# A change to a kernel

A Trainium2 kernel in raw Bass for eight cores. Each change is traced through the code before it is run; then its result is given, and at the end why.

## The inputs

From the reference program:

~~~python
D_MODEL = 1024
BATCH = 8
SEQ = 2048
DEPTH = 1
ATTN_HEADS = 8
QK_NOPE_DIM = 64
QK_ROPE_DIM = 32
QK_HEAD_DIM = QK_NOPE_DIM + QK_ROPE_DIM
V_HEAD_DIM = 64
Q_LORA_RANK = D_MODEL // 4
KV_LORA_RANK = D_MODEL // 8
ROPE_THETA = 10000.0
Q_BLOCK = 128
ATTN_WIDTH = ATTN_HEADS * V_HEAD_DIM
SSM_HEADS = 8
SSM_HEAD_DIM = 64
SSM_INNER = SSM_HEADS * SSM_HEAD_DIM
SSM_GROUPS = 2
SSM_STATE = 128
SSM_CONV = 5
SSM_CHUNK = 128
SSM_CONV_CH = SSM_INNER + 2 * SSM_GROUPS * SSM_STATE
D_MIX = ATTN_WIDTH + SSM_INNER
D_FF = 4 * D_MODEL
EPS = 1e-6
IN_SPLITS = (Q_LORA_RANK, KV_LORA_RANK, QK_ROPE_DIM, SSM_INNER, SSM_CONV_CH, 2 * SSM_HEADS)
IN_WIDTH = Q_LORA_RANK + KV_LORA_RANK + QK_ROPE_DIM + SSM_INNER + SSM_CONV_CH + 2 * SSM_HEADS
def setup_inputs(seed: int = 0) -> dict:
    key = jax.random.key(seed)
    ks = jax.random.split(key, 24)
    f32 = jnp.float32
    def nrm(k, shape, fan_in):
        return jax.random.normal(k, shape, f32) * (fan_in ** -0.5)
    def gain(k, shape):
        return 1.0 + 0.02 * jax.random.normal(k, shape, f32)
    x = jax.random.normal(ks[0], (BATCH, SEQ, D_MODEL), f32)
    positions = (jnp.arange(SEQ, dtype=jnp.int32)[None, :]
                 + jax.random.randint(ks[1], (BATCH, 1), 0, 4096, dtype=jnp.int32))
    a_log_fwd = jnp.log(jax.random.uniform(ks[13], (DEPTH, SSM_HEADS), f32, 1.0, 16.0))
    a_log_bwd = jnp.log(jax.random.uniform(ks[14], (DEPTH, SSM_HEADS), f32, 1.0, 16.0))
    def dt_bias(k):
        dt = jnp.exp(jax.random.uniform(k, (DEPTH, SSM_HEADS), f32, np.log(1e-3), np.log(1e-1)))
        return dt + jnp.log(-jnp.expm1(-dt))
    return {
        'x': x,
        'positions': positions,
        'ln_mix_g': gain(ks[2], (DEPTH, D_MODEL)),
        'w_in': nrm(ks[3], (DEPTH, D_MODEL, IN_WIDTH), D_MODEL),
        'q_a_norm_g': gain(ks[4], (DEPTH, Q_LORA_RANK)),
        'w_uq': nrm(ks[5], (DEPTH, Q_LORA_RANK, ATTN_HEADS * QK_HEAD_DIM), Q_LORA_RANK),
        'kv_a_norm_g': gain(ks[6], (DEPTH, KV_LORA_RANK)),
        'w_ukv': nrm(ks[7], (DEPTH, KV_LORA_RANK, ATTN_HEADS * (QK_NOPE_DIM + V_HEAD_DIM)), KV_LORA_RANK),
        'q_norm_g': gain(ks[8], (DEPTH, QK_HEAD_DIM)),
        'k_norm_g': gain(ks[9], (DEPTH, QK_HEAD_DIM)),
        'attn_out_norm_g': gain(ks[10], (DEPTH, ATTN_WIDTH)),
        'conv_w': nrm(ks[11], (DEPTH, SSM_CONV, 1, SSM_CONV_CH), SSM_CONV),
        'conv_b': 0.02 * jax.random.normal(ks[12], (DEPTH, SSM_CONV_CH), f32),
        'a_log_fwd': a_log_fwd,
        'a_log_bwd': a_log_bwd,
        'dt_bias_fwd': dt_bias(ks[15]),
        'dt_bias_bwd': dt_bias(ks[16]),
        'd_skip': gain(ks[17], (DEPTH, SSM_HEADS)),
        'ssm_norm_g': gain(ks[18], (DEPTH, SSM_INNER)),
        'w_out': nrm(ks[19], (DEPTH, D_MIX, D_MODEL), D_MIX),
        'ln_mlp_g': gain(ks[20], (DEPTH, D_MODEL)),
        'w_mlp_up': nrm(ks[21], (DEPTH, D_MODEL, D_FF), D_MODEL),
        'w_mlp_down': nrm(ks[22], (DEPTH, D_FF, D_MODEL), D_FF),
    }
~~~

## The kernel

This version passes the check below. Parts that the changes do not touch are left out, as marked.

~~~python
import math
from contextlib import ExitStack
import numpy as np
import concourse.bass as bass
import concourse.mybir as mybir
from concourse.bass_utils import run_bass_kernel_spmd
F32 = mybir.dt.float32
BF16 = mybir.dt.bfloat16
I32 = mybir.dt.int32
AF = mybir.ActivationFunctionType
ALU = mybir.AluOpType
AX = mybir.AxisListType
S = 2048
D = 1024
NT = 16
EPS = 1e-6
IN_W = 1968
C_LNMIX, C_LNMLP, C_QA, C_KVA, C_GK, C_GQ, C_GATT, C_GSSM, C_CONVB, C_CONVW, NCOL = 0, 8, 16, 18, 19, 20, 21, 29, 33, 41, 81
B_DTB, B_ALOG, B_DSKIP, B_GQR, B_GKR, B_INVF, NBC = 0, 16, 32, 40, 72, 104, 120
NEG = -30000.0
MAGIC = 12582912.0
TWO_PI = 2.0 * math.pi
C1 = 6.28125
C2 = TWO_PI - C1
def build_nc():
    nc = bass.Bass("TRN2", target_bir_lowering=False)
    x_d = nc.dram_tensor("x", [S, D], F32, kind="ExternalInput").ap()
    pos_d = nc.dram_tensor("pos", [128, NT], I32, kind="ExternalInput").ap()
    pcol_d = nc.dram_tensor("pcol", [128, NCOL], F32, kind="ExternalInput").ap()
    pbc_d = nc.dram_tensor("pbc", [128, NBC], F32, kind="ExternalInput").ap()
    w_in_d = nc.dram_tensor("w_in", [D, IN_W], F32, kind="ExternalInput").ap()
    w_uq_d = nc.dram_tensor("w_uq", [256, 768], F32, kind="ExternalInput").ap()
    w_ukv_d = nc.dram_tensor("w_ukv", [128, 1024], F32, kind="ExternalInput").ap()
    w_out_d = nc.dram_tensor("w_out", [D, D], F32, kind="ExternalInput").ap()
    w_up_d = nc.dram_tensor("w_up", [D, 4096], F32, kind="ExternalInput").ap()
    w_dn_d = nc.dram_tensor("w_dn", [4096, D], F32, kind="ExternalInput").ap()
    out_d = nc.dram_tensor("out", [S, D], F32, kind="ExternalOutput").ap()
    T, A, V, G, Y = nc.tensor, nc.scalar, nc.vector, nc.gpsimd, nc.sync
    with ExitStack() as es:
        sem = lambda name: es.enter_context(nc.semaphore(name))
        sb = lambda name, shape, dt=F32: es.enter_context(nc.sbuf_tensor("s_" + name, shape, dt))
        s_a, s_v, s_g = sem("a_own"), sem("v_own"), sem("g_own")
        own = {"a": 0, "v": 0, "g": 0}
        def a_then(ins):
            own["a"] += 1
            ins.then_inc(s_a, 1)
            A.wait_ge(s_a, own["a"])
        def v_then(ins):
            own["v"] += 1
            ins.then_inc(s_v, 1)
            V.wait_ge(s_v, own["v"])
        def g_then(ins):
            own["g"] += 1
            ins.then_inc(s_g, 1)
            G.wait_ge(s_g, own["g"])
        def bc(ap, n, axis, shape):
            return ap.unsqueeze(axis).to_broadcast(shape)
        pcol = sb("pcol", [128, NCOL])
        pbc = sb("pbc", [128, NBC])
        posi = sb("posi", [128, NT], I32)
        ident_f = sb("ident_f", [128, 128])
        ident_b = sb("ident_b", [128, 128], BF16)
        ones_b = sb("ones_b", [128, 128], BF16)
        ones_f = sb("ones_f", [128, 128])
# ... lines 65 to 67 left out
        d_par, g_const = sem("d_par"), sem("g_const")
        Y.dma_start(out=pcol[:], in_=pcol_d).then_inc(d_par, 16)
        Y.dma_start(out=pbc[:], in_=pbc_d).then_inc(d_par, 16)
        Y.dma_start(out=posi[:], in_=pos_d).then_inc(d_par, 16)
        PAR = 48
        g_then(G.memset(ident_f[:], 1.0))
        g_then(G.affine_select(out=ident_f[:], in_=ident_f[:], pattern=[[1, 128]], compare_op=ALU.is_equal,
                               fill=0.0, base=0, channel_multiplier=-1))
        G.tensor_copy(ident_b[:], ident_f[:]).then_inc(g_const, 1)
        G.memset(ones_b[:], 1.0).then_inc(g_const, 1)
        G.memset(ones_f[:], 1.0).then_inc(g_const, 1)
        G.memset(epsb[:], EPS).then_inc(g_const, 1)
        CONST = 4
        def tk(t):
            return slice(t * 128, (t + 1) * 128)
        v_QT, a_KT, v_mixE, d_modd = sem("v_QT"), sem("a_KT"), sem("v_mixE"), sem("d_modd")
        with ExitStack() as ph:
            sbp = lambda name, shape, dt=F32: ph.enter_context(nc.sbuf_tensor("s_" + name, shape, dt))
            QT = sbp("QT", [96, 8, S], BF16)
            KT = sbp("KT", [96, 8, S], BF16)
            Vt = sbp("Vt", [128, NT, 8, 65], BF16)
            sincos = sbp("sincos", [128, 2, NT, 16])
            with ExitStack() as ph2:
                sb2 = lambda name, shape, dt=F32: ph2.enter_context(nc.sbuf_tensor("s_" + name, shape, dt))
                ps2 = lambda name, shape, dt=F32: ph2.enter_context(nc.psum_tensor("p_" + name, shape, dt))
                posf = sb2("posf", [128, NT])
                ang = sb2("ang", [128, 2, NT, 16])
                kk = sb2("kk", [128, 2, NT, 16])
                r1 = sb2("r1", [128, 2, NT, 16])
                wA = sb2("wA", [128, 8, 416], BF16)
                wuq = sb2("wuq", [128, 2, 768], BF16)
# ... lines 99 to 134 left out
                def pool_loads():
                    for dc in range(8):
                        G.dma_start(out=wA[:, dc, :], in_=w_in_d[dc * 128:(dc + 1) * 128, 0:416]).then_inc(d_wA, 16)
                    G.dma_start(out=wuq[:], in_=w_uq_d.rearrange("(c p) n -> p c n", p=128)).then_inc(d_wq, 16)
                    G.dma_start(out=wukv[:], in_=w_ukv_d).then_inc(d_wq, 16)
                    for t in range(NT):
                        G.memset(Vt[:, t, :, 64:65], 1.0).then_inc(g_ones, 1)
                def sp1():
                    for t in range(NT):
                        if t >= 3:
                            Y.wait_ge(a_xn, t - 2)
                        Y.dma_start(out=xt[t % 3][:], in_=x_d[tk(t), :]).then_inc(d_x[t % 3], 16)
                def dve_rope():
                    V.wait_ge(d_par, PAR)
                    v_then(V.tensor_copy(posf[:], posi[:]))
                    v_then(V.tensor_tensor(ang[:, 0], bc(pbc[:, B_INVF:B_INVF + 16], NT, 1, [128, NT, 16]),
                                           bc(posf[:], 16, 2, [128, NT, 16]), ALU.mult))
                    v_then(V.tensor_scalar(ang[:, 1], ang[:, 0], math.pi / 2, None, ALU.add))
                    v_then(V.tensor_scalar(kk[:], ang[:], 1.0 / TWO_PI, MAGIC, ALU.mult, ALU.add))
                    v_then(V.tensor_scalar(kk[:], kk[:], MAGIC, None, ALU.subtract))
                    v_then(V.scalar_tensor_tensor(r1[:], kk[:], -C1, ang[:], ALU.mult, ALU.add))
                    v_then(V.scalar_tensor_tensor(r1[:], kk[:], -C2, r1[:], ALU.mult, ALU.add))
                    V.tensor_scalar(r1[:], r1[:], math.pi, -math.pi, ALU.min, ALU.max).then_inc(v_rope, 1)
                    V.tensor_copy(gmix[:], bc(pcol[:, C_LNMIX:C_LNMIX + 8], 128, 2, [128, 8, 128])).then_inc(v_rope, 1)
                def pe1():
                    T.wait_ge(g_const, CONST)
                    for step in range(NT + 9):
                        t = step - 9
                        if 0 <= t < NT:
# ... lines 164 to 168 left out
                            for h in range(8):
                                ins = T.transpose(ps_t2[0:96, h * 128:(h + 1) * 128], Ktm[i2][:, h, :], ident_b[:])
                            ins.then_inc(p_Kt, 1)
                            T.wait_ge(v_Qn, t + 1)
                            T.wait_ge(g_Qr, t + 1)
                            T.wait_ge(a_cT, min(NT, t + 3))
                            for h in range(8):
                                ins = T.transpose(ps_t[0:96, h * 128:(h + 1) * 128], Qtm[i2][:, h, :], ident_b[:])
                            ins.then_inc(p_Qt, 1)
                        t = step - 6
                        if 0 <= t < NT:
# ... lines 180 to 184 left out
                            for c in range(3):
                                ins = T.transpose(ps_t[:, c * 128:(c + 1) * 128], cn[t % 2][:, c * 128:(c + 1) * 128], ident_b[:])
                            ins.then_inc(p_cT, 1)
                        t = step - 4
                        if 0 <= t < NT:
# ... lines 190 to 192 left out
                            else:
                                T.wait_ge(v_kpe, t)
                            for dc in range(8):
                                ins = T.matmul(psA[:, 0:416], lhsT=hT[:, dc, tk(t)], rhs=wA[:, dc, :], start=dc == 0, stop=dc == 7)
                            ins.then_inc(p_A, 1)
                        t = step - 2
                        if 0 <= t < NT:
                            T.wait_ge(a_xn, t + 1)
                            if t > 0:
                                T.wait_ge(v_hT, t)
                            for dc in range(8):
                                ins = T.transpose(ps_trh[:, dc * 128:(dc + 1) * 128], xn[t % 2][:, dc * 128:(dc + 1) * 128], ident_b[:])
                            ins.then_inc(p_trh, 1)
                        t = step - 7
# ... lines 207 to 224 left out
                def act1():
                    A.wait_ge(v_rope, 1)
                    A.activation(sincos[:], r1[:], AF.Sin).then_inc(a_rope, 1)
                    A.wait_ge(g_const, CONST)
                    for step in range(NT + 9):
                        t = step - 9
                        if 0 <= t < NT:
                            A.wait_ge(p_Kt, t + 1)
                            A.mul(KT[:, :, tk(t)], ps_t2[0:96, :].rearrange("p (h k) -> p h k", k=128), pcol[0:96, C_GK:C_GK + 1]).then_inc(a_KT, 1)
                        t = step - 8
                        if 0 <= t < NT:
                            kv3 = psKV[:].rearrange("p (h d) -> p h d", d=128)
                            A.wait_ge(p_KV, t + 1)
                            if t > 0:
                                A.wait_ge(v_rk, t)
                                A.wait_ge(v_rq, t)
                            A.activation(scr[:, 0:512].rearrange("p (h d) -> p h d", d=64), kv3[:, :, 0:64], AF.Square).then_inc(a_sk, 1)
                            A.activation(scrq[:, 0:768], psQ[:, 0:768], AF.Square).then_inc(a_sq, 1)
                            A.copy(Vt[:, t, :, 0:64], kv3[:, :, 64:128]).then_inc(a_V, 1)
                            A.wait_ge(v_rk, t + 1)
                            A.activation(ssh[:, 1, :], ssh[:, 0, :], AF.Sqrt, bias=epsb[:, 0:1], scale=1.0 / 96)
                            A.wait_ge(v_rq, t + 1)
                            A.activation(ssh[:, 3, :], ssh[:, 2, :], AF.Sqrt, bias=epsb[:, 0:1], scale=1.0 / 96).then_inc(a_rk, 1)
                        t = step - 6
                        if 0 <= t < NT:
                            r4 = t % 4
                            A.wait_ge(p_cT, t + 1)
                            if t >= 4:
                                A.wait_ge(p_KV, t - 3)
                            for c in range(2):
                                A.mul(cqT[:, c, tk(r4)], ps_t[:, c * 128:(c + 1) * 128], pcol[:, C_QA + c:C_QA + c + 1])
                            A.mul(ckvT[:, tk(r4)], ps_t[:, 256:384], pcol[:, C_KVA:C_KVA + 1]).then_inc(a_cT, 1)
                        t = step - 5
                        if 0 <= t < NT:
                            S_ = st[:, t, :]
                            A.wait_ge(p_A, t + 1)
                            A.activation(scrb[:, 0:256], psA[:, 0:256], AF.Square, accum_out=S_[:, 0:1])
                            A.activation(scrb[:, 256:384], psA[:, 256:384], AF.Square, accum_out=S_[:, 1:2])
                            a_then(A.activation(scrb[:, 384:416], psA[:, 384:416], AF.Square, accum_out=S_[:, 2:3]))
                            A.activation(S_[:, 3:4], S_[:, 0:1], AF.Sqrt, bias=epsb[:, 0:1], scale=1.0 / 256)
                            A.activation(S_[:, 4:5], S_[:, 1:2], AF.Sqrt, bias=epsb[:, 0:1], scale=1.0 / 128).then_inc(a_st, 1)
                        t = step - 1
                        if 0 <= t < NT:
                            A.wait_ge(v_rs, t + 1)
                            if t >= 2:
                                A.wait_ge(p_trh, t - 1)
                            A.mul(xn[t % 2][:], xt[t % 3][:], ssx[:, t, 1:2]).then_inc(a_xn, 1)
                        t = step
                        if 0 <= t < NT:
                            A.wait_ge(d_x[t % 3], 16 * (t // 3 + 1))
                            a_then(A.activation(sq_scr[:], xt[t % 3][:], AF.Square, accum_out=ssx[:, t, 0:1]))
                            A.activation(ssx[:, t, 1:2], ssx[:, t, 0:1], AF.Sqrt, bias=epsb[:, 0:1], scale=1.0 / D).then_inc(a_ss, 1)
                def dve1():
                    dve_rope()
                    for step in range(NT + 9):
                        t = step - 9
                        if 0 <= t < NT:
                            V.wait_ge(p_Qt, t + 1)
                            V.tensor_scalar(QT[:, :, tk(t)], ps_t[0:96, :].rearrange("p (h k) -> p h k", k=128), pcol[0:96, C_GQ:C_GQ + 1], None,
                                            ALU.mult).then_inc(v_QT, 1)
                        t = step - 8
                        if 0 <= t < NT:
                            i2 = t % 2
                            q3 = psQ[:, 0:768].rearrange("p (h d) -> p h d", d=96)
                            kv3 = psKV[:].rearrange("p (h d) -> p h d", d=128)
                            rk, rq = ssh[:, 1, :], ssh[:, 3, :]
                            V.wait_ge(a_sk, t + 1)
                            if t > 0:
                                V.wait_ge(a_rk, t)
                            v_then(V.tensor_reduce(ssh[:, 0, :], scr[:, 0:512].rearrange("p (h d) -> p h d", d=64), AX.X, ALU.add))
                            V.tensor_scalar(ssh[:, 0, :], ssh[:, 0, :], st[:, t, 2:3], None, ALU.add).then_inc(v_rk, 1)
                            V.wait_ge(a_sq, t + 1)
                            V.tensor_reduce(ssh[:, 2, :], scrq[:, 0:768].rearrange("p (h d) -> p h d", d=96), AX.X, ALU.add).then_inc(v_rq, 1)
                            V.wait_ge(a_rk, t + 1)
                            if t > 0:
                                V.wait_ge(g_Kr, t)
                                V.wait_ge(g_Qr, t)
                            V.reciprocal(ssh[:, 1, :], ssh[:, 1, :])
                            v_then(V.reciprocal(ssh[:, 3, :], ssh[:, 3, :]))
                            V.tensor_tensor(qn[:], q3, bc(rq, 96, 2, [128, 8, 96]), ALU.mult).then_inc(v_qn, 1)
                            V.wait_ge(a_V, t + 1)
                            if t >= 2:
                                V.wait_ge(p_Qt, t - 1)
                            V.tensor_tensor(Ktm[i2][:, :, 0:64], kv3[:, :, 0:64], bc(rk, 64, 2, [128, 8, 64]), ALU.mult).then_inc(v_Kn, 1)
                            V.wait_ge(v_qn, t + 1)
                            V.tensor_copy(Qtm[i2][:, :, 0:64], qn[:, :, 0:64]).then_inc(v_Qn, 1)
                        t = step - 5
                        if 0 <= t < NT:
                            S_ = st[:, t, :]
                            V.wait_ge(a_st, t + 1)
                            v_then(V.reciprocal(S_[:, 5:7], S_[:, 3:5]))
                            if t >= 2:
                                V.wait_ge(p_cT, t - 1)
                            V.tensor_scalar(cn[t % 2][:, 0:256], psA[:, 0:256], S_[:, 5:6], None, ALU.mult)
                            V.tensor_scalar(cn[t % 2][:, 256:384], psA[:, 256:384], S_[:, 6:7], None, ALU.mult).then_inc(v_cn, 1)
                            V.tensor_tensor(kpe[:, t, :], psA[:, 384:416], pbc[:, B_GKR:B_GKR + 32], ALU.mult).then_inc(v_kpe, 1)
                        t = step - 3
                        if 0 <= t < NT:
                            V.wait_ge(p_trh, t + 1)
                            if t == 0:
                                V.wait_ge(v_rope, 2)
                            V.tensor_tensor(hT[:, :, tk(t)], ps_trh[:].rearrange("p (c k) -> p c k", k=128), gmix[:], ALU.mult).then_inc(v_hT, 1)
                        t = step
                        if 0 <= t < NT:
                            V.wait_ge(a_ss, t + 1)
                            V.reciprocal(ssx[:, t, 1:2], ssx[:, t, 1:2]).then_inc(v_rs, 1)
                def pool1():
                    pool_loads()
                    G.wait_ge(a_rope, 1)
                    for step in range(NT + 9):
                        t = step - 8
                        if 0 <= t < NT:
                            i2 = t % 2
                            rk = ssh[:, 1, :]
                            cs4 = bc(sincos[:, :, t, :], 8, 2, [128, 2, 8, 16])
                            G.wait_ge(v_qn, t + 1)
                            G.wait_ge(g_kpr, t + 1)
                            if t >= 2:
                                G.wait_ge(p_Qt, t - 1)
                            G.tensor_tensor(Ktm[i2][:, :, 64:96], bc(kpr[:, t, :], 8, 1, [128, 8, 32]), bc(rk, 32, 2, [128, 8, 32]),
                                            ALU.mult).then_inc(g_Kr, 1)
                            if t > 0:
                                G.wait_ge(g_Qr, t)
                            g_then(G.tensor_tensor(qr[:], qn[:, :, 64:96], bc(pbc[:, B_GQR:B_GQR + 32], 8, 1, [128, 8, 32]), ALU.mult))
                            G.tensor_tensor(qtmp[:, 0:2], bc(qr[:, :, 0:16], 2, 1, [128, 2, 8, 16]), cs4, ALU.mult)
                            g_then(G.tensor_tensor(qtmp[:, 2:4], bc(qr[:, :, 16:32], 2, 1, [128, 2, 8, 16]), cs4, ALU.mult))
                            G.tensor_tensor(Qtm[i2][:, :, 64:80], qtmp[:, 1], qtmp[:, 2], ALU.subtract)
                            G.tensor_tensor(Qtm[i2][:, :, 80:96], qtmp[:, 3], qtmp[:, 0], ALU.add).then_inc(g_Qr, 1)
                        t = step - 5
                        if 0 <= t < NT:
                            kp = kpe[:, t, :]
                            cs2 = sincos[:, :, t, :]
                            G.wait_ge(v_kpe, t + 1)
                            if t > 0:
                                G.wait_ge(g_kpr, t)
                            G.tensor_tensor(ktmp[:, 0:2, :], bc(kp[:, 0:16], 2, 1, [128, 2, 16]), cs2, ALU.mult)
                            g_then(G.tensor_tensor(ktmp[:, 2:4, :], bc(kp[:, 16:32], 2, 1, [128, 2, 16]), cs2, ALU.mult))
                            G.tensor_tensor(kpr[:, t, 0:16], ktmp[:, 1, :], ktmp[:, 2, :], ALU.subtract)
                            G.tensor_tensor(kpr[:, t, 16:32], ktmp[:, 3, :], ktmp[:, 0, :], ALU.add).then_inc(g_kpr, 1)
                pool1()
                sp1()
                pe1()
                act1()
                dve1()
            with ExitStack() as ph3:
                sb3 = lambda name, shape, dt=F32: ph3.enter_context(nc.sbuf_tensor("s_" + name, shape, dt))
                ps3 = lambda name, shape, dt=F32: ph3.enter_context(nc.psum_tensor("p_" + name, shape, dt))
                NPL, NPT = 4, 6
                ps_l = [ps3(f"ps_l{i}", [128, 512]) for i in range(NPL)]
                ps_o = [ps3(f"ps_o{i}", [65, 512]) for i in range(2)]
                ps_d = ps3("ps_d", [64, 512])
                ps_s = ps3("ps_s", [64, 512])
                PT = [sb3(f"PT{i}", [128, 512], BF16) for i in range(NPT)]
                osb = [sb3(f"osb{i}", [65, 512]) for i in range(2)]
                rden = sb3("rden", [64, 512])
                att = sb3("att", [64, 8, 512])
                sqa = sb3("sqa", [64, 8, 512], BF16)
                rstd_a = sb3("rstd_a", [64, 512])
                modd = sb3("modd", [64, 4, 512], BF16)
                dh = sb3("dh", [65, 2, 512], BF16)
# ... lines 385 to 389 left out
                N_IT = 4 * 8 * NT
                STEPS = N_IT + 32
                def at(step, first, every, n):
                    k, r = divmod(step - first, every)
                    return k if r == 0 and 0 <= k < n else None
                def qsl(qc):
                    return slice(qc * 512, (qc + 1) * 512)
                def split(i):
                    return i // 128, i // 16 % 8, i % 16
# ... lines 399 to 431 left out
                def act2():
                    A.wait_ge(v_QT, NT)
                    for step in range(STEPS):
                        i = step - 1
                        if 0 <= i < N_IT:
                            A.wait_ge(p_L, i + 1)
                            if i >= NPT:
                                A.wait_ge(p_PV, i - NPT + 1)
                            A.activation(PT[i % NPT][:], ps_l[i % NPL][:], AF.Exp, scale=scale).then_inc(a_E, 1)
                        qc = at(step, 154, 128, 4)
                        if qc is not None:
                            A.wait_ge(p_s, qc + 1)
                            if qc > 0:
                                A.wait_ge(v_mixE, qc)
                            a_then(A.activation(rstd_a[:], ps_s[:], AF.Ln, bias=epsb[0:64, 0:1], scale=1.0 / 512))
                            A.activation(rstd_a[:], rstd_a[:], AF.Exp, scale=-0.5).then_inc(a_rs, 1)
                def dve2():
                    V.wait_ge(a_KT, NT)
                    for step in range(STEPS):
                        hh = at(step, 19, 16, 32)
                        if hh is not None:
                            V.wait_ge(p_PV, 16 * (hh + 1))
                            V.tensor_copy(osb[hh % 2][:], ps_o[hh % 2][:]).then_inc(v_osb, 1)
                        hh = at(step, 20, 16, 32)
                        if hh is not None:
                            o64 = osb[hh % 2][64:65, :]
                            V.wait_ge(v_osb, hh + 1)
                            if hh > 0:
                                V.wait_ge(p_d, hh)
                            v_then(V.tensor_copy(dh[64:65, 0, :], o64))
                            v_then(V.tensor_copy(dtmp[64:65, :], dh[64:65, 0, :]))
                            V.tensor_tensor(dh[64:65, 1, :], o64, dtmp[64:65, :], ALU.subtract).then_inc(v_dh, 1)
                        hh = at(step, 28, 16, 32)
                        if hh is not None:
                            h = hh % 8
                            V.wait_ge(p_d, hh + 1)
                            V.reciprocal(rden[:], ps_d[:]).then_inc(v_rden, 1)
                            V.wait_ge(v_rden, hh + 1)
                            if hh >= 8:
                                V.wait_ge(g_sqa, hh - 7)
                            V.tensor_tensor(att[:, h, :], osb[hh % 2][0:64, :], rden[:], ALU.mult).then_inc(v_att, 1)
                        qc = at(step, 154, 128, 4)
                        if qc is not None:
                            V.wait_ge(a_rs, qc + 1)
                            if qc > 0:
                                V.wait_ge(d_modd, 16 * qc)
                            for h in range(1, 8, 2):
                                ins = V.scalar_tensor_tensor(modd[:, h // 2, :], att[:, h, :], pcol[0:64, C_GATT + h:C_GATT + h + 1], rstd_a[:],
                                                             ALU.mult, ALU.mult)
                            ins.then_inc(v_modd, 1)
                            for h in range(0, 8, 2):
                                ins = V.scalar_tensor_tensor(mixA[0:64, h // 2, qsl(qc)], att[:, h, :], pcol[0:64, C_GATT + h:C_GATT + h + 1],
                                                             rstd_a[:], ALU.mult, ALU.mult)
                            ins.then_inc(v_mixE, 1)
                def pool2():
                    G.wait_ge(v_QT, NT)
                    G.wait_ge(a_KT, NT)
                    for hh in range(32):
                        h, qc = hh % 8, hh // 8
                        G.wait_ge(v_att, hh + 1)
                        if qc > 0:
                            G.wait_ge(p_s, qc)
                        G.tensor_tensor(sqa[:, h, :], att[:, h, :], att[:, h, :], ALU.mult).then_inc(g_sqa, 1)
                def sp2():
                    for qc in range(4):
                        Y.wait_ge(v_modd, qc + 1)
                        Y.dma_start(out=mixA[64:128, :, qsl(qc)], in_=modd[:]).then_inc(d_modd, 16)
                pe2()
                act2()
                dve2()
                pool2()
                sp2()
        mixS = sb("mixS", [128, 4, S], BF16)
        wo = sb("wo", [128, 8, D], BF16)
        d_wo, v_mixS = sem("d_wo"), sem("v_mixS")
        with ExitStack() as phS:
            sbS = lambda name, shape, dt=F32: phS.enter_context(nc.sbuf_tensor("s_" + name, shape, dt))
            zact = sbS("zact", [128, NT, 512], BF16)
            xbcT = sbS("xbcT", [128, 8, S], BF16)
            xs_tm = sbS("xs_tm", [128, NT, 512], BF16)
            B_tm = sbS("B_tm", [128, NT, 256], BF16)
            dtsb = sbS("dtsb", [128, 2, NT, 8])
            Tm = sbS("Tm", [128, 2, 128])
            nmask = sbS("nmask", [128, 2, 128], BF16)
            dskipI = sbS("dskipI", [128, 8, 128], BF16)
            gssm = sbS("gssm", [128, 4, 128])
            a_bc = sbS("a_bc", [128, 16])
            g_ssd, v_set, a_abc = sem("g_ssd"), sem("v_set"), sem("a_abc")
            a_dt, a_c, v_tr, a_z = sem("a_dt"), sem("a_c"), sem("v_tr"), sem("a_z")
            g_pad = sem("g_pad")
            with ExitStack() as ph4:
                sb4 = lambda name, shape, dt=F32: ph4.enter_context(nc.sbuf_tensor("s_" + name, shape, dt))
                ps4 = lambda name, shape, dt=F32: ph4.enter_context(nc.psum_tensor("p_" + name, shape, dt))
                wB = sb4("wB", [128, 8, 1552], BF16)
                diag = sb4("diag", [128, 5, 8, 128], BF16)
                raw = [sb4(f"raw{i}", [128, S + 4], BF16) for i in range(2)]
                dtx = sb4("dtx", [128, NT, 16])
                psZ = [ps4(f"psZ{i}", [128, 512]) for i in range(2)]
                psDT = ps4("psDT", [128, 512])
                psX = [ps4(f"psX{i}", [128, 512]) for i in range(2)]
                psC = [ps4(f"psC{i}", [128, 512]) for i in range(2)]
                ps_tr4 = ps4("ps_tr4", [128, 1024], BF16)
                d_wBz, d_wBd, d_wBx = sem("d_wBz"), sem("d_wBd"), sem("d_wBx")
                v_diag, p_z, p_dt, v_dt = sem("v_diag"), sem("p_z"), sem("p_dt"), sem("v_dt")
                p_x, v_raw, p_c, p_t4 = sem("p_x"), sem("v_raw"), sem("p_c"), sem("p_t4")
                def pool3():
                    G.wait_ge(v_mixE, 4)
                    G.wait_ge(d_modd, 64)
                    for dc in range(8):
                        G.dma_start(out=wB[:, dc, 0:512], in_=w_in_d[dc * 128:(dc + 1) * 128, 416:928]).then_inc(d_wBz, 16)
                    G.dma_start(out=wB[:, :, 1536:1552], in_=w_in_d[:, 1952:1968].rearrange("(c p) n -> p c n", p=128)).then_inc(d_wBd, 16)
                    for dc in range(8):
                        G.dma_start(out=wB[:, dc, 512:1536], in_=w_in_d[dc * 128:(dc + 1) * 128, 928:1952]).then_inc(d_wBx, 16)
                    for i in range(2):
                        G.memset(raw[i][:, 0:2], 0.0)
                        G.memset(raw[i][:, S + 2:S + 4], 0.0).then_inc(g_pad, 1)
                    g_then(G.memset(Tm[:], 1.0))
                    G.affine_select(out=Tm[:, 0, :], in_=Tm[:, 0, :], pattern=[[1, 128]], compare_op=ALU.is_ge,
                                    fill=0.0, base=0, channel_multiplier=-1).then_inc(g_ssd, 1)
                    G.affine_select(out=Tm[:, 1, :], in_=Tm[:, 1, :], pattern=[[-1, 128]], compare_op=ALU.is_ge,
                                    fill=0.0, base=0, channel_multiplier=1).then_inc(g_ssd, 1)
                    g_then(G.memset(nmask[:], 0.0))
                    G.affine_select(out=nmask[:, 0, :], in_=nmask[:, 0, :], pattern=[[1, 128]], compare_op=ALU.is_ge,
                                    fill=NEG, base=0, channel_multiplier=-1).then_inc(g_ssd, 1)
                    G.affine_select(out=nmask[:, 1, :], in_=nmask[:, 1, :], pattern=[[-1, 128]], compare_op=ALU.is_ge,
                                    fill=NEG, base=0, channel_multiplier=1).then_inc(g_ssd, 1)
                    for h in range(8):
                        G.tensor_scalar(dskipI[:, h, :], ident_b[:], pbc[:, B_DSKIP + h:B_DSKIP + h + 1], None, ALU.mult).then_inc(g_ssd, 1)
                SSDC = 12
                def pe3():
                    T.wait_ge(v_mixE, 4)
                    for t in range(NT):
                        if t == 0:
                            T.wait_ge(d_wBz, 128)
                        if t >= 2:
                            T.wait_ge(a_z, t - 1)
                        for dc in range(8):
                            ins = T.matmul(psZ[t % 2][:], lhsT=hT[:, dc, tk(t)], rhs=wB[:, dc, 0:512], start=dc == 0, stop=dc == 7)
                        ins.then_inc(p_z, 1)
                    for t in range(NT):
                        if t == 0:
                            T.wait_ge(d_wBd, 16)
                        else:
                            T.wait_ge(v_dt, t)
                        for dc in range(8):
                            ins = T.matmul(psDT[:, 0:16], lhsT=hT[:, dc, tk(t)], rhs=wB[:, dc, 1536:1552], start=dc == 0, stop=dc == 7)
                        ins.then_inc(p_dt, 1)
                    T.wait_ge(d_wBx, 128)
                    T.wait_ge(v_diag, 1)
                    for step in range(10):
                        cc = step - 2
                        if 0 <= cc < 6:
                            for half in range(2):
                                T.wait_ge(a_c, 4 * cc + 2 * half + 2)
                                if 2 * cc + half > 0:
                                    T.wait_ge(v_tr, 2 * cc + half)
                                for tl in range(8):
                                    ins = T.transpose(ps_tr4[:, tk(tl)], xbcT[:, cc, tk(half * 8 + tl)], ident_b[:])
                                ins.then_inc(p_t4, 1)
                        cc = step - 1
                        if 0 <= cc < 8:
                            rw = raw[cc % 2]
                            for j in range(4):
                                n = 4 * cc + j
                                if j == 0:
                                    T.wait_ge(v_raw, 4 * cc + 4)
                                    T.wait_ge(g_pad, 2)
                                if n >= 2:
                                    T.wait_ge(a_c, n - 1)
                                for k in range(5):
                                    ins = T.matmul(psC[n % 2][:], lhsT=diag[:, k, cc, :], rhs=rw[:, j * 512 + k:j * 512 + k + 512], start=k == 0, stop=k == 4)
                                ins.then_inc(p_c, 1)
                        cc = step
                        if 0 <= cc < 8:
                            for j in range(4):
                                n = 4 * cc + j
                                if n >= 2:
                                    T.wait_ge(v_raw, n - 1)
                                for dc in range(8):
                                    ins = T.matmul(psX[n % 2][:], lhsT=wB[:, dc, 512 + cc * 128:512 + (cc + 1) * 128],
                                                   rhs=hT[:, dc, j * 512:(j + 1) * 512], start=dc == 0, stop=dc == 7)
                                ins.then_inc(p_x, 1)
                def act3():
                    A.wait_ge(v_mixE, 4)
                    A.wait_ge(d_modd, 64)
                    a_then(A.activation(a_bc[:], pbc[:, B_ALOG:B_ALOG + 16], AF.Exp))
                    A.mul(a_bc[:], a_bc[:], -1.0).then_inc(a_abc, 1)
                    for t in range(NT):
                        A.wait_ge(p_z, t + 1)
                        A.activation(zact[:, t, :], psZ[t % 2][:], AF.Silu).then_inc(a_z, 1)
                    A.wait_ge(v_dt, NT)
                    a_then(A.activation(dtx[:], dtx[:], AF.Exp))
                    A.activation(dtsb[:].rearrange("p d c h -> p c d h"), dtx[:].rearrange("p c (d h) -> p c d h", h=8), AF.Ln, bias=1.0).then_inc(a_dt, 1)
                    for cc in range(8):
                        for j in range(4):
                            n = 4 * cc + j
                            A.wait_ge(p_c, n + 1)
                            A.activation(xbcT[:, cc, j * 512:(j + 1) * 512], psC[n % 2][:], AF.Silu, bias=pcol[:, C_CONVB + cc:C_CONVB + cc + 1]).then_inc(a_c, 1)
                def dve3():
                    V.wait_ge(d_modd, 64)
                    V.tensor_copy(gssm[:], bc(pcol[:, C_GSSM:C_GSSM + 4], 128, 2, [128, 4, 128])).then_inc(v_diag, 1)
                    V.tensor_tensor(diag[:].rearrange("p k c n -> p (k c) n"), bc(ident_b[:], 40, 1, [128, 40, 128]),
                                    bc(pcol[:, C_CONVW:C_CONVW + 40], 128, 2, [128, 40, 128]), ALU.mult).then_inc(v_diag, 1)
                    for t in range(NT):
                        V.wait_ge(p_dt, t + 1)
                        V.tensor_tensor(dtx[:, t, :], psDT[:, 0:16], pbc[:, B_DTB:B_DTB + 16], ALU.add).then_inc(v_dt, 1)
                    V.wait_ge(g_pad, 2)
                    for step in range(10):
                        cc = step - 2
                        if 0 <= cc < 6:
                            for half in range(2):
                                V.wait_ge(p_t4, 2 * cc + half + 1)
                                src = ps_tr4[:].rearrange("p (t k) -> p t k", k=128)
                                if cc < 4:
                                    V.tensor_copy(xs_tm[:, half * 8:(half + 1) * 8, tk(cc)], src).then_inc(v_tr, 1)
                                else:
                                    V.tensor_copy(B_tm[:, half * 8:(half + 1) * 8, tk(cc - 4)], src).then_inc(v_tr, 1)
                        cc = step
                        if 0 <= cc < 8:
                            for j in range(4):
                                n = 4 * cc + j
                                V.wait_ge(p_x, n + 1)
                                if cc >= 2 and j == 0:
                                    V.wait_ge(p_c, 4 * (cc - 1))
                                V.tensor_copy(raw[cc % 2][:, 2 + j * 512:2 + (j + 1) * 512], psX[n % 2][:]).then_inc(v_raw, 1)
                pool3()
                pe3()
                act3()
                dve3()
            with ExitStack() as ph5:
                sb5 = lambda name, shape, dt=F32: ph5.enter_context(nc.sbuf_tensor("s_" + name, shape, dt))
                ps5 = lambda name, shape, dt=F32: ph5.enter_context(nc.psum_tensor("p_" + name, shape, dt))
                da = sb5("da", [128, 2, NT, 8])
                acs = sb5("acs", [128, 2, NT, 8])
                negu = sb5("negu", [128, 2, NT, 8])
                eacs = sb5("eacs", [128, 2, NT, 8])
                wsb = sb5("wsb", [128, 2, NT, 8])
                cdec = sb5("cdec", [128, 2, NT, 8])
                tmp5 = sb5("tmp5", [128, 256])
                ypart = hT[:].bitcast(F32).rearrange("p a (b c) -> p (a b) c", c=512)
                state = [sb5(f"state{d_}", [128, 512]) for d_ in range(2)]
                prevbf = [sb5(f"prevbf{d_}", [128, 512], BF16) for d_ in range(2)]
                Et = [sb5(f"Et{i}", [128, 8, 128], BF16) for i in range(2)]
                Mt = [sb5(f"Mt{i}", [128, 8, 128], BF16) for i in range(2)]
                xsw = [sb5(f"xsw{i}", [128, 512], BF16) for i in range(2)]
# ... lines 677 to 698 left out
                NU = 2 * NT
# ... lines 700 to 718 left out
                def dve_state(i, c, d_):
# ... lines 720 to 727 left out
                    else:
                        V.wait_ge(a_prev, i)
                    v_then(V.tensor_tensor(h8(state[d_][:]), h8(state[d_][:]), bc(cdec[:, d_, c, :], 64, 2, [128, 8, 64]), ALU.mult))
                    V.wait_ge(p_st, n + 1)
                    V.tensor_tensor(state[d_][:], state[d_][:], ps_st[:], ALU.add).then_inc(v_st, 1)
# ... lines 733 to 738 left out
                    if d_ == 1 and i < 3:
                        V.wait_ge(g_yadd, NT - 1)
                    V.tensor_tensor(h8(t1[:]), h8(ps_yo[:]), bc(eacs[:, d_, c, :], 64, 2, [128, 8, 64]), ALU.mult).then_inc(v_t1, 1)
                def pe4():
                    T.wait_ge(g_ssd, SSDC)
# ... lines 744 to 750 left out
                    for step in range(NU + 4):
# ... lines 752 to 776 left out
                        if 0 <= u < NU:
                            c, g = divmod(u, 2)
                            for d_ in range(2):
# ... lines 780 to 782 left out
                                for hl in range(4):
# ... lines 784 to 786 left out
                                    T.matmul(o_, lhsT=da_lo[:, d_, c, h:h + 1].to_broadcast([128, 128]), rhs=Tb16[:, d_, :], start=False, stop=False)
                                    ins = T.matmul(o_, lhsT=ident_b[:], rhs=nmask[:, d_, :], start=False, stop=True)
                                ins.then_inc(p_zz, 1)
                    for step in range(NT + 4):
# ... lines 791 to 794 left out
                        if 0 <= i < NT:
# ... lines 796 to 800 left out
                            for j in range(4):
                                ins = T.transpose(ps_tr5[:, tk(j)], ynb[:, tk(j)], ident_b[:])
                            ins.then_inc(p_tr5, 1)
                def act4():
# ... lines 805 to 854 left out
                def dve4():
# ... lines 856 to 875 left out
                    for step in range(NU + 4):
                        u = step - 2
                        if 0 <= u < NU:
                            V.wait_ge(a_Et, 2 * u + 2)
                            V.wait_ge(p_cb, u + 1)
                            if u >= 2:
                                V.wait_ge(p_y, u - 1)
                            V.tensor_tensor(Mt[u % 2][:], Et[u % 2][:], bc(ps_cbtr[:, 0:128], 8, 1, [128, 8, 128]), ALU.mult).then_inc(v_Mt, 1)
                        u = step - 4
                        if 0 <= u < NU and u % 2 == 1:
# ... lines 886 to 906 left out
                def pool4():
# ... lines 908 to 912 left out
                    for step in range(NU + 4):
# ... lines 914 to 925 left out
                        if 0 <= u < NU and u % 2 == 1:
                            c = u // 2
                            if c >= 2:
                                G.wait_ge(p_st, c - 1)
                            G.tensor_tensor(h8(xsw[c % 2][:]), h8(xs_tm[:, c, :]), bc(wsb[:, 0, c, :], 64, 2, [128, 8, 64]), ALU.mult).then_inc(g_xsw, 1)
                    for step in range(NT + 4):
                        i = step
                        if 0 <= i < NT:
                            c = NT - 1 - i
                            G.wait_ge(p_st, NT + max(0, i - 1))
                            G.tensor_tensor(h8(xsw[c % 2][:]), h8(xs_tm[:, c, :]), bc(wsb[:, 1, c, :], 64, 2, [128, 8, 64]), ALU.mult).then_inc(g_xsw, 1)
                        i = step - 2
                        if 0 <= i < NT:
# ... lines 939 to 954 left out
        with ExitStack() as ph6:
            sb6 = lambda name, shape, dt=F32: ph6.enter_context(nc.sbuf_tensor("s_" + name, shape, dt))
            ps6 = lambda name, shape, dt=F32: ph6.enter_context(nc.psum_tensor("p_" + name, shape, dt))
# ... lines 958 to 966 left out
            def sp5():
                Y.wait_ge(v_mixS, NT)
                for t in range(NT):
                    if t >= 2:
                        Y.wait_ge(v_x1, t - 1)
                    Y.dma_start(out=xt6[t % 2][:], in_=x_d[tk(t), :]).then_inc(d_x6[t % 2], 16)
            def pe5():
                T.wait_ge(d_wo, 128)
                T.wait_ge(v_mixS, NT)
                for step in range(NT + 3):
                    t = step - 3
                    if 0 <= t < NT:
                        T.wait_ge(a_xn6, t + 1)
                        if t >= 2:
                            T.wait_ge(v_hT6, t - 1)
                        for dc in range(8):
                            ins = T.transpose(ps_t6[t % 2][:, tk(dc)], xn6[t % 2][:, tk(dc)], ident_b[:])
                        ins.then_inc(p_t6, 1)
                    t = step
# ... lines 986 to 1009 left out
            def dve5():
                V.wait_ge(a_yn, NT)
                V.tensor_copy(gmlp[:], bc(pcol[:, C_LNMLP:C_LNMLP + 8], 128, 2, [128, 8, 128])).then_inc(v_g6, 1)
                for step in range(NT + 4):
                    t = step - 4
# ... lines 1015 to 1026 left out
            def pool5():
                G.wait_ge(v_mixS, NT)
                G.dma_start(out=wup0[:], in_=w_up_d[:, 0:512].rearrange("(c p) f -> p c f", p=128)).then_inc(d_wup[0], 16)
                G.dma_start(out=wdn0[:], in_=w_dn_d[0:512, :].rearrange("(c p) n -> p c n", p=128)).then_inc(d_wdn[0], 16)
# ... lines 1031 to 1035 left out
        with ExitStack() as ph7:
            sb7 = lambda name, shape, dt=F32: ph7.enter_context(nc.sbuf_tensor("s_" + name, shape, dt))
            ps7 = lambda name, shape, dt=F32: ph7.enter_context(nc.psum_tensor("p_" + name, shape, dt))
            NFG = 8
# ... lines 1040 to 1065 left out
            def pe6():
                T.wait_ge(v_hT6, NT)
                for fg in range(NFG):
                    sl = fg % 2
                    T.wait_ge(d_wup[sl], 16 * (fg // 2 + 1))
                    for fc in range(4):
                        for tb in range(4):
                            iu = fg * 16 + fc * 4 + tb
                            if iu >= 4:
                                T.wait_ge(a_rl, iu - 3)
                            for dc in range(8):
                                ins = T.matmul(psU[iu % 4][:], lhsT=wup[sl][:, dc, tk(fc)], rhs=hT[:, dc, tb * 512:(tb + 1) * 512], start=dc == 0, stop=dc == 7)
                            ins.then_inc(p_u, 1)
                    T.wait_ge(d_wdn[sl], 16 * (fg // 2 + 1))
# ... lines 1080 to 1090 left out
            def act6():
                A.wait_ge(v_hT6, NT)
                for iu in range(NFG * 16):
                    A.wait_ge(p_u, iu + 1)
                    if iu >= 2:
                        A.wait_ge(g_act, iu - 1)
                    A.activation(rl[iu % 2][:], psU[iu % 4][:], AF.Relu).then_inc(a_rl, 1)
            def dve6():
                for n in range(NFG * 32):
                    t, half = n % 32 // 2, n % 2
                    cs = slice(half * 512, (half + 1) * 512)
                    V.wait_ge(p_dn, n + 1)
                    if n >= 32:
                        V.wait_ge(v_acc, n - 31)
                    V.tensor_tensor(x1[:, t, cs], x1[:, t, cs], psD[n % 4][:], ALU.add).then_inc(v_acc, 1)
            def sp6():
                for t in range(NT):
                    Y.wait_ge(v_acc, 32 * (NFG - 1) + 2 * (t + 1))
                    Y.dma_start(out=out_d[tk(t), :], in_=x1[:, t, :]).then_inc(d_out, 16)
                Y.wait_ge(d_out, 16 * NT)
# ... lines 1111 to 1116 left out
def _host_params(inp, b):
    f = np.float32
    pcol = np.zeros((128, NCOL), f)
    col = lambda v, n: np.ascontiguousarray(np.asarray(v, f).reshape(n, 128).T)
    pcol[:, C_LNMIX:C_LNMIX + 8] = col(inp["ln_mix_g"][0], 8)
    pcol[:, C_LNMLP:C_LNMLP + 8] = col(inp["ln_mlp_g"][0], 8)
    pcol[:, C_QA:C_QA + 2] = col(inp["q_a_norm_g"][0], 2)
    pcol[:, C_KVA:C_KVA + 1] = col(inp["kv_a_norm_g"][0], 1)
    pcol[:, C_GK] = 1.0
    pcol[0:64, C_GK] = inp["k_norm_g"][0][0:64]
    pcol[:, C_GQ] = 1.0
    pcol[0:64, C_GQ] = inp["q_norm_g"][0][0:64]
    pcol[0:64, C_GATT:C_GATT + 8] = np.asarray(inp["attn_out_norm_g"][0], f).reshape(8, 64).T
# ... lines 1130 to 1147 left out
_NC_CACHE = {}
# ... lines 1149 to 1155 left out
        pcol, pbc, pos = _host_params(inp, b)
# ... lines 1157 to 1169 left out
~~~

## The check

Each version is built for the chip and then run in the instruction-level simulator with its race detector on. The run must end, and the outputs must be finite and agree with the reference within bounds. A version can fail by a data race, a semaphore race, a deadlock, NaN or inf, wrong values, a read of memory that it has not written, or a refusal by the build. The simulator fills memory that was never written with NaN and refuses most reads of bytes that still belong to an earlier tile.

## Change 1, to the kernel above

~~~diff
--- before.py
+++ after.py
@@ -80,6 +80,8 @@
         CONST = 4
         def tk(t):
             return slice(t * 128, (t + 1) * 128)
+        phW = ExitStack()
+        d_wBz, d_wBd, d_wBx, v_diag = sem("d_wBz"), sem("d_wBd"), sem("d_wBx"), sem("v_diag")
         v_QT, a_KT, v_mixE, d_modd = sem("v_QT"), sem("a_KT"), sem("v_mixE"), sem("d_modd")
         with ExitStack() as ph:
             sbp = lambda name, shape, dt=F32: ph.enter_context(nc.sbuf_tensor("s_" + name, shape, dt))
@@ -366,6 +368,8 @@
                 pe1()
                 act1()
                 dve1()
+            wB = phW.enter_context(nc.sbuf_tensor("s_wB", [128, 8, 1552], BF16, side="right"))
+            diag = phW.enter_context(nc.sbuf_tensor("s_diag", [128, 5, 8, 128], BF16, side="right"))
             with ExitStack() as ph3:
                 sb3 = lambda name, shape, dt=F32: ph3.enter_context(nc.sbuf_tensor("s_" + name, shape, dt))
                 ps3 = lambda name, shape, dt=F32: ph3.enter_context(nc.psum_tensor("p_" + name, shape, dt))
@@ -447,6 +451,8 @@
                             A.activation(rstd_a[:], rstd_a[:], AF.Exp, scale=-0.5).then_inc(a_rs, 1)
                 def dve2():
                     V.wait_ge(a_KT, NT)
+                    V.tensor_tensor(diag[:].rearrange("p k c n -> p (k c) n"), bc(ident_b[:], 40, 1, [128, 40, 128]),
+                                    bc(pcol[:, C_CONVW:C_CONVW + 40], 128, 2, [128, 40, 128]), ALU.mult).then_inc(v_diag, 1)
                     for step in range(STEPS):
                         hh = at(step, 19, 16, 32)
                         if hh is not None:
@@ -486,6 +492,11 @@
                 def pool2():
                     G.wait_ge(v_QT, NT)
                     G.wait_ge(a_KT, NT)
+                    for dc in range(8):
+                        G.dma_start(out=wB[:, dc, 0:512], in_=w_in_d[dc * 128:(dc + 1) * 128, 416:928]).then_inc(d_wBz, 16)
+                    G.dma_start(out=wB[:, :, 1536:1552], in_=w_in_d[:, 1952:1968].rearrange("(c p) n -> p c n", p=128)).then_inc(d_wBd, 16)
+                    for dc in range(8):
+                        G.dma_start(out=wB[:, dc, 512:1536], in_=w_in_d[dc * 128:(dc + 1) * 128, 928:1952]).then_inc(d_wBx, 16)
                     for hh in range(32):
                         h, qc = hh % 8, hh // 8
                         G.wait_ge(v_att, hh + 1)
@@ -522,8 +533,6 @@
             with ExitStack() as ph4:
                 sb4 = lambda name, shape, dt=F32: ph4.enter_context(nc.sbuf_tensor("s_" + name, shape, dt))
                 ps4 = lambda name, shape, dt=F32: ph4.enter_context(nc.psum_tensor("p_" + name, shape, dt))
-                wB = sb4("wB", [128, 8, 1552], BF16)
-                diag = sb4("diag", [128, 5, 8, 128], BF16)
                 raw = [sb4(f"raw{i}", [128, S + 4], BF16) for i in range(2)]
                 dtx = sb4("dtx", [128, NT, 16])
                 psZ = [ps4(f"psZ{i}", [128, 512]) for i in range(2)]
@@ -531,17 +540,11 @@
                 psX = [ps4(f"psX{i}", [128, 512]) for i in range(2)]
                 psC = [ps4(f"psC{i}", [128, 512]) for i in range(2)]
                 ps_tr4 = ps4("ps_tr4", [128, 1024], BF16)
-                d_wBz, d_wBd, d_wBx = sem("d_wBz"), sem("d_wBd"), sem("d_wBx")
-                v_diag, p_z, p_dt, v_dt = sem("v_diag"), sem("p_z"), sem("p_dt"), sem("v_dt")
+                p_z, p_dt, v_dt = sem("p_z"), sem("p_dt"), sem("v_dt")
                 p_x, v_raw, p_c, p_t4 = sem("p_x"), sem("v_raw"), sem("p_c"), sem("p_t4")
                 def pool3():
                     G.wait_ge(v_mixE, 4)
                     G.wait_ge(d_modd, 64)
-                    for dc in range(8):
-                        G.dma_start(out=wB[:, dc, 0:512], in_=w_in_d[dc * 128:(dc + 1) * 128, 416:928]).then_inc(d_wBz, 16)
-                    G.dma_start(out=wB[:, :, 1536:1552], in_=w_in_d[:, 1952:1968].rearrange("(c p) n -> p c n", p=128)).then_inc(d_wBd, 16)
-                    for dc in range(8):
-                        G.dma_start(out=wB[:, dc, 512:1536], in_=w_in_d[dc * 128:(dc + 1) * 128, 928:1952]).then_inc(d_wBx, 16)
                     for i in range(2):
                         G.memset(raw[i][:, 0:2], 0.0)
                         G.memset(raw[i][:, S + 2:S + 4], 0.0).then_inc(g_pad, 1)
@@ -630,8 +633,6 @@
                 def dve3():
                     V.wait_ge(d_modd, 64)
                     V.tensor_copy(gssm[:], bc(pcol[:, C_GSSM:C_GSSM + 4], 128, 2, [128, 4, 128])).then_inc(v_diag, 1)
-                    V.tensor_tensor(diag[:].rearrange("p k c n -> p (k c) n"), bc(ident_b[:], 40, 1, [128, 40, 128]),
-                                    bc(pcol[:, C_CONVW:C_CONVW + 40], 128, 2, [128, 40, 128]), ALU.mult).then_inc(v_diag, 1)
                     for t in range(NT):
                         V.wait_ge(p_dt, t + 1)
                         V.tensor_tensor(dtx[:, t, :], psDT[:, 0:16], pbc[:, B_DTB:B_DTB + 16], ALU.add).then_inc(v_dt, 1)
@@ -658,6 +659,7 @@
                 pe3()
                 act3()
                 dve3()
+            phW.close()
             with ExitStack() as ph5:
                 sb5 = lambda name, shape, dt=F32: ph5.enter_context(nc.sbuf_tensor("s_" + name, shape, dt))
                 ps5 = lambda name, shape, dt=F32: ph5.enter_context(nc.psum_tensor("p_" + name, shape, dt))
~~~

### Trace

1. The diff, in order.
- `phW = ExitStack()` opens early; the creation of semaphores `d_wBz, d_wBd, d_wBx, v_diag` moves up beside it.
- After ph2 closes and before ph3 opens, `wB` [128, 8, 1552] BF16 and `diag` [128, 5, 8, 128] BF16 are allocated with `side="right"`.
- dve2 gains the `diag` product and its `v_diag` increment.
- pool2 gains 17 weight DMAs, behind `v_QT` and `a_KT`.
- ph4 loses both allocations and those semaphores; pool3 loses the DMAs; dve3 loses the `diag` product.
- `phW.close()` comes after phase 4 and before ph5.

2. Does moving the DMAs change their counts? `d_wBz` still receives 8 x 16 = 128, `d_wBd` 16, `d_wBx` 128. pe3 waits for 128, 16 and 128, the full totals, so no partial completion satisfies them. The sources and BF16 destinations are unchanged, and the cast stays on the GpSimd queue. Counts close.

3. `v_diag` order. Before, the gssm copy made it 1 and diag made it 2. Now diag makes it 1 in dve2 and gssm makes it 2 in dve3. `T.wait_ge(v_diag, 1)` in pe3 now names diag's own completion, a tighter match. Both increments come from the DVE. Consumers of gssm lie in omitted lines (dve4 among them), so their waits are not judged.

4. New operands. The diag inputs `ident_b` and `pcol` are SBUF, and the broadcasts keep dim 0 at 128 partitions; the product shape is [128, 40, 128], as before. `ident_b` was finished under `g_const`, and pe1 waited for that before the transposes behind `a_KT`. `pcol` is covered by `V.wait_ge(d_par, PAR)` in dve_rope. Legal and ordered.

5. Could the right-hand bytes still be in use by phase 1? Pool waits for `v_QT` = 16 and `a_KT` = 16. The last Qtm transposes precede QT's last write through `p_Qt`, and the last Ktm transposes precede KT's through `p_Kt`. Those chains also cover the Pool results `g_Qr` and `g_Kr`. The DVE has waited for `p_Qt` 16 itself, and then for `a_KT` 16. No unordered reader appears in the printed lines.

6. Lifetime now matters: wB and diag live together with QT, KT, Vt and all of ph3. The new tensors cost 8·1552·2 = 24832 and 5·8·128·2 = 10240, in all 35072 bytes per partition. Does that fit beside ph3?

7. Outer tensors: pcol 324, pbc 480, posi 64, ident_f 512, ident_b 256, ones_b 256, ones_f 512, together 2404. epsb adds at least 4. hT is [128, 8, 2048] BF16 by its uses (`hT[:, dc, tk(t)]`, bitcast into 16 x 512 F32), 32768. mixA takes `[64:128, :, qsl(qc)]` from the BF16 `modd` of four blocks, so 4·2048·2 = 16384. The declarations of hT, mixA and epsb are not printed, but hT is read from phase 1 to phase 7 and mixA is written throughout phase 2. Sum 51560.

8. ph: QT 32768, KT 32768, Vt 16·8·65·2 = 16640, sincos 2048; 84224. Tensors of 96 partitions still take their bytes on every partition.

9. ph3 printed: PT 6·1024 = 6144, osb 4096, rden 2048, att 16384, sqa 8192, rstd_a 2048, modd 4096, dh 2048; 45056. `dtmp`, used at `dtmp[64:65, :]` over 512 columns, is declared in an omitted line; it is left at zero here and would probably add 2048.

10. Total before the change: 51560 + 84224 + 45056 = 180840. After it: 215912 without dtmp, about 217960 with it.

11. The limit: the Trainium skill's SBUF page gives 224 KiB active per partition on trn2, less a 16 KiB descriptor scratch, about 208 KiB = 212992 bytes. The excess is 2920 bytes without dtmp and about 4968 with it. Does the passing kernel contradict that limit? Its phase 4: outer 51560, mixS and wo 32768, the phS tensors 80448, then wB, diag, raw 8208 and dtx 1024; total 209080, which fits under 212992. So the limit agrees with a passing phase, and the new peak lies above it.

12. Right-side placement does not help, since both ends share one space and sincos, QT and KT remain live until ph exits. In phase 4 the total is unchanged at 209080, and `phW.close()` frees the right side before ph5. Only the ph3 peak grows.

13. Weighing: counts, operand legality and reuse of phase 1 bytes close. The space overrun is met first, while the kernel is being built, on every schedule. The remaining doubt is the exact scratch reserve, because the margin is under 5 KiB. The forecast is that allocation during ph3 is refused.

Verdict before the run: the build refuses it (chance of passing: 17 in 100).

### Result

The version was refused by the build.

~~~text
AssertionError: ran out of SBUF while allocating tensor s_modd (dt.bfloat16[64, 4, 512]); need 4096B, have 3008B (base=191264, top=194272)
  line 1154, in kernel: _NC_CACHE["nc"] = build_nc()
  line 387, in build_nc: modd = sb3("modd", [64, 4, 512], BF16)
  line 374, in <lambda>: sb3 = lambda name, shape, dt=F32: ph3.enter_context(nc.sbuf_tensor("s_" + name, shape, dt))
~~~

## Trying a fix

Steps 6 to 12 found this overrun. The message confirms it in ph3: `s_modd` needs 4096 bytes and 3008 remain (base=191264, top=194272), with `wB` and `diag` live on the right. `dh` and likely `dtmp` need 2048 each afterwards, so about 5184 bytes must be freed while both stay early.

~~~diff
--- before.py
+++ after.py
@@ -381,9 +381,8 @@
                 PT = [sb3(f"PT{i}", [128, 512], BF16) for i in range(NPT)]
                 osb = [sb3(f"osb{i}", [65, 512]) for i in range(2)]
-                rden = sb3("rden", [64, 512])
                 att = sb3("att", [64, 8, 512])
                 sqa = sb3("sqa", [64, 8, 512], BF16)
                 rstd_a = sb3("rstd_a", [64, 512])
-                modd = sb3("modd", [64, 4, 512], BF16)
+                modd = sqa[:, 0:4, :]
                 dh = sb3("dh", [65, 2, 512], BF16)
                 dtmp = sb3("dtmp", [65, 512])
@@ -472,9 +471,9 @@
                             h = hh % 8
                             V.wait_ge(p_d, hh + 1)
-                            V.reciprocal(rden[:], ps_d[:]).then_inc(v_rden, 1)
-                            V.wait_ge(v_rden, hh + 1)
                             if hh >= 8:
                                 V.wait_ge(g_sqa, hh - 7)
-                            V.tensor_tensor(att[:, h, :], osb[hh % 2][0:64, :], rden[:], ALU.mult).then_inc(v_att, 1)
+                            V.reciprocal(att[:, h, :], ps_d[:]).then_inc(v_rden, 1)
+                            V.wait_ge(v_rden, hh + 1)
+                            V.tensor_tensor(att[:, h, :], osb[hh % 2][0:64, :], att[:, h, :], ALU.mult).then_inc(v_att, 1)
                         qc = at(step, 154, 128, 4)
                         if qc is not None:
@@ -503,9 +502,10 @@
                         if qc > 0:
                             G.wait_ge(p_s, qc)
+                            G.wait_ge(d_modd, 16 * qc)
                         G.tensor_tensor(sqa[:, h, :], att[:, h, :], att[:, h, :], ALU.mult).then_inc(g_sqa, 1)
                 def sp2():
                     for qc in range(4):
                         Y.wait_ge(v_modd, qc + 1)
-                        Y.dma_start(out=mixA[64:128, :, qsl(qc)], in_=modd[:]).then_inc(d_modd, 16)
+                        Y.dma_start(out=mixA[64:128, :, qsl(qc)], in_=modd).then_inc(d_modd, 16)
                 pe2()
                 act2()
~~~

Dropping `rden` and laying `modd` over the first half of `sqa` frees 6144 bytes, likely leaving 960. `a_rs` puts the `modd` writes behind the reads of `sqa`, and the new Pool wait on `d_modd` protects the DMA's source. The reciprocal now waits for `g_sqa` before it fills `att`. The risks are another tensor in the left-out declarations, and an unprinted use of `rden`; both look smaller than the space gained. Chance of passing: 82 in 100.

The patched version failed with a data race.

~~~text
RaceCondition: Single-core race (core 0)
WRITE(s_att) without proper synchronization with prior op READ(s_att) which is DVE instruction #307, but this WRITE is only synchronized with DVE instructions through #302.
Prior Instruction I-6272 : DVE TensorScalarPtr out=[dt.bfloat16@s_mixA_set:[[8192, 64], [1, 512]]] in=[dt.float32@s_att_set:[[4096, 64], [1, 512]], dt.float32@s_pcol_set+21:[[81, 64], [1, 1]], dt.float32@s_rstd_a_set:[[512, 64], [1, 512]]] op0=AluOpType.mult reverse0=False op1=AluOpType.mult reverse1=False apply_transpose=False is_tensor_scalar_addr=False is_scalar_tensor_tensor=True is_tensor_tensor_scan=False negate_second_output=False 
Current Instruction I-6278 : DVE Reciprocal out=[dt.float32@s_att_set:[[4096, 64], [1, 512]]] in=[dt.float32@p_ps_d_set:[[512, 64], [1, 512]]]  update:S[v_rden]++1
~~~

### A second try, on top of the first

The build's space fault is gone; the first patch fell short in ordering. At step 154, `dve2` reads `att` in the products for `modd` and `mixA`. Two steps later, head 8 reuses `att[:, 0, :]`. Formerly its reciprocal wrote `rden`, and the wait on that reciprocal's `v_rden` also drained the products before `att` was rewritten. The patch made the reciprocal itself the first writer of `att`, ahead of that wait. `g_sqa` covers only the Pool's reads, so the detector finds the Reciprocal synchronized through DVE instruction #302 and a read by #307. The last `mixA` product increments `v_mixE` once per block. A wait for `hh // 8` before the reciprocal covers every product of the earlier blocks, and frees no bytes wrongly.

~~~diff
--- before.py
+++ after.py
@@ -473,4 +473,5 @@
                             if hh >= 8:
                                 V.wait_ge(g_sqa, hh - 7)
+                                V.wait_ge(v_mixE, hh // 8)
                             V.reciprocal(att[:, h, :], ps_d[:]).then_inc(v_rden, 1)
                             V.wait_ge(v_rden, hh + 1)
~~~

For heads 8 to 31 the count `hh // 8` was issued by the DVE two or more steps earlier, so the wait cannot deadlock and it orders the reads of `att` before the reciprocal. Space is unchanged. What remains is a race that the first report hid, chiefly around `modd` lying over `sqa`, or around bytes that phase 4 reuses at new offsets. The waits on `p_s`, `a_rs` and `d_modd` speak against both. Chance of passing: 86 in 100.

The patched version passed the check.

The pass confirms that the layout fits with `wB` and `diag` both early, and that the reported race is gone; the patched version was not run on a chip. The patch cures both faults. Its added order has a cost: the Pool's first square of blocks 1 to 3 waits for the `modd` DMA, and from head 8 on the reciprocal waits for `g_sqa` and for the products that `v_mixE` counts. Dropping `rden` assumed no use of it in left-out lines. The hunks of the first patch were not tested apart. The wait on `v_mixE` is the only difference between the last two runs, so it is what removed the reported race.

## Why change 1 failed

The deciding rule is that live tensors from both ends of SBUF share one partition budget; the message's remaining room bears it out, and the sizes come from the code. Before the change, `wB` and `diag` were allocated in ph4, after `ph` had released `QT`, `KT`, `Vt` and `sincos`.

The first patch added a second fault. The race report shows its rule: a write must be ordered after earlier reads of the same bytes, even when one engine issues both. In the kernel above, `V.wait_ge(v_rden, hh + 1)` stood between those reads and the first write of `att`.

On a chip. The build refuses this version, so no program exists and nothing reaches a chip.

The trace in hindsight. Steps 6 to 11 decided the build fault. The first tensor to fail, `modd`, was not named. Step 11's excess of 2920 bytes recounts correctly against its limit; the message's figures make it 4096 + 2048 - 3008 = 3136 without `dtmp`, 216 more, from 184 bytes under the base and 32 at the top. The phase 4 total of 209080 recounts. Steps 7 and 9 inferred `hT`, `mixA`, `epsb` and `dtmp` from uses, their declarations being left out; the first patch's context later prints `dtmp` as [65, 512], which is the 2048 bytes that step 9 expected. The message's figures fit the 16 KiB reserve that step 13 doubted. Step 5's ordering of the reused bytes held in the check, where the patched version ran with the early `wB` and `diag`.

To carry over. When a tensor is allocated earlier to prefetch or precompute, add its bytes to the peak of every phase it now spans, scratch reserve included; placing it at the other end of SBUF gives no extra room. When a buffer is then removed to make room, check which wait had ordered the writes that move to another buffer.
